# A change to a kernel

A Trainium2 kernel in Tile. Each change is traced through the code before it is run; then its result is given, and at the end why.

## The inputs

From the reference program:

~~~python
D_MODEL = 1024
BATCH = 1
SEQ = 512
DEPTH = 1
D_CONV = 1024
CONV_K = 31
D_RNN = 1280
LRU_HEADS = 16
LRU_BLOCK = D_RNN // LRU_HEADS
LRU_CONV_K = 4
LRU_C = 8.0
D_FF = ((int(math.ceil(8 * D_MODEL / 3)) + 255) // 256) * 256
IN_SPLITS = (2 * D_CONV, D_RNN, D_RNN, D_MODEL, D_MODEL)
D_IN = sum(IN_SPLITS)
EPS = 1e-6
kernel_name = "hybrid_conformer_conv_rglru_gated_block"
_drawn_inputs = setup_inputs
def setup_inputs(seed: int = 0) -> dict:
    key = jax.random.key(seed)
    ks = jax.random.split(key, 32)
    f32 = jnp.float32
    L = DEPTH
    def nrm(k, shape, fan_in, scale=1.0):
        return jax.random.normal(k, shape, f32) * (scale * fan_in ** -0.5)
    def small(k, shape, s=0.02):
        return jax.random.normal(k, shape, f32) * s
    x = jax.random.normal(ks[0], (BATCH, SEQ, D_MODEL), f32)
    a0 = jax.random.uniform(ks[16], (L, D_RNN), f32, 0.9, 0.999)
    lru_lambda = jnp.log(a0) - jnp.log1p(-a0)
    return {
        "x": x,
        "norm1_g": 1.0 + small(ks[1], (L, D_MODEL)),
        "w_in": nrm(ks[2], (L, D_MODEL, D_IN), D_MODEL),
        "b_in": small(ks[3], (L, D_IN)),
        "conv_dw_w": nrm(ks[4], (L, CONV_K, D_CONV), CONV_K),
        "conv_dw_b": small(ks[5], (L, D_CONV)),
        "conv_ln_g": 1.0 + small(ks[6], (L, D_CONV)),
        "conv_ln_b": small(ks[7], (L, D_CONV)),
        "conv_w_out": nrm(ks[8], (L, D_CONV, D_MODEL), D_CONV),
        "conv_b_out": small(ks[9], (L, D_MODEL)),
        "lru_conv_w": nrm(ks[10], (L, LRU_CONV_K, D_RNN), LRU_CONV_K),
        "lru_conv_b": small(ks[11], (L, D_RNN)),
        "lru_wa": nrm(ks[12], (L, LRU_HEADS, LRU_BLOCK, LRU_BLOCK), LRU_BLOCK),
        "lru_ba": small(ks[13], (L, D_RNN)),
        "lru_wx": nrm(ks[14], (L, LRU_HEADS, LRU_BLOCK, LRU_BLOCK), LRU_BLOCK),
        "lru_bx": small(ks[15], (L, D_RNN)),
        "lru_lambda": lru_lambda,
        "lru_w_out": nrm(ks[17], (L, D_RNN, D_MODEL), D_RNN),
        "w_mix_out": nrm(ks[18], (L, D_MODEL, D_MODEL), D_MODEL),
        "norm2_g": 1.0 + small(ks[19], (L, D_MODEL)),
        "ffn_w1": nrm(ks[20], (L, D_MODEL, D_FF), D_MODEL),
        "ffn_w3": nrm(ks[21], (L, D_MODEL, D_FF), D_MODEL),
        "ffn_w2": nrm(ks[22], (L, D_FF, D_MODEL), D_FF),
        "norm_f_g": 1.0 + small(ks[23], (D_MODEL,)),
    }
def setup_inputs(seed=0):
    import zlib
    import numpy as np
    out = dict(_drawn_inputs(seed))
    spreads = {}
    factors = {'norm1_g': 5.179,
     'b_in': 2.971,
     'conv_dw_b': 16.362,
     'conv_ln_g': 40.078,
     'conv_ln_b': 42.212,
     'conv_b_out': 30.379,
     'lru_conv_b': 11.073,
     'lru_ba': 41.321,
     'lru_bx': 35.742,
     'norm2_g': 16.303,
     'norm_f_g': 24.489}
    for name, (base, spread) in spreads.items():
        noise = np.random.default_rng([zlib.crc32(name.encode()), seed]).standard_normal(out[name].shape)
        drawn = base * np.exp(spread * noise) if base else spread * noise
        out[name] = __import__('jax').numpy.asarray(drawn.astype(out[name].dtype))
    for name, factor in factors.items():
        out[name] = (out[name] * factor).astype(out[name].dtype)
    return out
~~~

## The kernel

This version passes the check below.

~~~python
from contextlib import ExitStack
import concourse.bass as bass
import concourse.tile as tile
from concourse import mybir
from concourse.masks import make_identity
from concourse._compat import with_exitstack
F32 = mybir.dt.float32
F32R = mybir.dt.float32r
AF = mybir.ActivationFunctionType
ALU = mybir.AluOpType
P = 128
T = 512
D = 1024
DC = 1024
DR = 1280
DF = 2816
KC = 31
KL = 4
EPS = 1e-6
LRU_C = 8.0
NH, HB = 16, 80
NT = T // P
ND = D // P
NR = DR // P
NF = DF // P
PAIRS, SINGLES, ROWT, SHORT = 18, 24, 10, 4
RAW = 4
HL = 5
AHEAD = 4
WARM = 12
ROWS = [
    ("norm1_g", 8), ("b_in", 52), ("conv_dw_b", 8), ("conv_ln_g", 8), ("conv_ln_b", 8),
    ("conv_b_out", 8), ("lru_conv_b", 10), ("lru_ba", 10), ("lru_bx", 10),
    ("lru_lambda", 10), ("norm2_g", 8), ("lru_conv_w", 40),
    ("conv_dw_w", 248),
]
def gate_pieces():
    out = []
    for j in range(5):
        lo, hi = P * j, P * (j + 1)
        heads = range(lo // HB, (hi - 1) // HB + 1)
        main, runs, blocks = [], [], []
        at = 0 if j % 2 else 16 * j
        for h in heads:
            c0, c1 = max(lo, HB * h), min(hi, HB * (h + 1))
            main.append((c0 - lo, c1 - c0, c0 - lo, c1 - c0, h, c0 - HB * h, c0 - HB * h))
            for r0, r1 in ((HB * h, c0), (c1, HB * (h + 1))):
                if r1 > r0:
                    assert r0 // P == (r1 - 1) // P
                    runs.append((at, r1 - r0, r0 // P, r0 % P))
                    blocks.append((at, r1 - r0, c0 - lo, c1 - c0, h, r0 - HB * h, c0 - HB * h))
                    at += r1 - r0
        out.append((main, runs, blocks, at if j % 2 else 96))
    return out
@with_exitstack
def tile_block(ctx, tc, a, out):
    nc = tc.nc
    pool = lambda name, bufs, **k: ctx.enter_context(tc.tile_pool(name=name, bufs=bufs, **k))
    consts = pool("consts", 1)
    raws = pool("raws", RAW)
    hls = pool("hls", HL)
    pairs = pool("pairs", PAIRS)
    psum = pool("psum", 6, space=bass.MemoryType.PSUM)
    psum2 = pool("psum2", 2, space=bass.MemoryType.PSUM)
    def tiles(tag, bufs):
        p_ = pool(tag, bufs)
        return lambda name, dtype=F32: p_.tile([P, T], dtype, tag=tag, name=name)
    longt, rowst, shortt = tiles("long", SINGLES), tiles("rows", ROWT), tiles("short", SHORT)
    def pairt(name, dtype=F32R):
        return pairs.tile([P, 2, T], dtype, tag="pair", name=name)
    def bank(name):
        return psum.tile([P, T], F32, tag="mm", name=name)
    def bank2(name):
        return psum2.tile([P, T], F32, tag="cv", name=name)
    vec, act, pe, pool_e = nc.vector, nc.scalar, nc.tensor, nc.gpsimd
    def sub(eng, o, x, y):
        eng.tensor_tensor(out=o, in0=x, in1=y, op=ALU.subtract)
    def split_to(h, l, full, eng, copy=act.copy):
        copy(h, full)
        sub(eng, l, full, h.bitcast(F32))
        return h, l
    def split(name, full, eng, p_=None, copy=act.copy):
        p_ = p_ or pairt(name)
        return split_to(p_[:, 0, :], p_[:, 1, :], full, eng, copy)
    chunks = []
    held = {}
    emitted = [0]
    def wchunk(key, src, kt, cols, where="hl"):
        chunks.append((key, src, kt, cols, where))
    def emit_chunk():
        key, src, kt, cols, where = chunks[emitted[0]]
        emitted[0] += 1
        n = kt * cols
        raw = raws.tile([P, 1024], F32, tag="raw", name=f"raw_{key}")
        rv = raw[:, :n]
        if callable(src):
            src(raw)
        else:
            nc.sync.dma_start(rv.rearrange("p (k n) -> p k n", k=kt), src)
        if where == "hl":
            hl = hls.tile([P, 2, 1024], F32R, tag="hl", name=f"hl_{key}")
            h, l = split_to(hl[:, 0, :n], hl[:, 1, :n], rv, pool_e)
            held[key] = (h.rearrange("p (k n) -> p k n", k=kt), l.rearrange("p (k n) -> p k n", k=kt))
        else:
            held[key] = [
                split_to(longt(f"{key}h{i}", F32R), longt(f"{key}l{i}", F32R), rv[:, i * T : (i + 1) * T], pool_e)
                for i in range(2)
            ]
    def emit_to(n):
        while emitted[0] < min(len(chunks), n):
            emit_chunk()
    def weights(key):
        i = next(i for i, c in enumerate(chunks) if c[0] == key)
        emit_to(i + 1 + AHEAD)
        return held.pop(key)
    w_in = a["w_in"][0].rearrange("(k p) n -> p k n", p=P)
    def w_in_chunk(m):
        wchunk(f"in{m}", w_in[:, :, m * P : (m + 1) * P], ND, P)
    GLU, RX, RG, GA, GB = 0, 16, 26, 36, 44
    GATES = [(0, 1), (2, 3), (4,), (5, 6), (7, 8), (9,)]
    pieces = gate_pieces()
    def gate_src(js):
        def load(raw):
            pool_e.memset(raw, 0.0)
            v = raw.rearrange("p (j g e n) -> p j g e n", j=2, g=2, e=2)
            for i, j in enumerate(js):
                main, runs, blocks, rows = pieces[j % 5]
                for gi, name in enumerate(("lru_wa", "lru_wx")):
                    for ei, blk in ((0, main), (1, blocks)):
                        for r, nr, c, ncol, h, hr, hc in blk:
                            nc.sync.dma_start(v[r : r + nr, i, gi, ei, c : c + ncol], a[name][0, h + 8 * (j // 5), hr : hr + nr, hc : hc + ncol])
        return load
    def gate_chunk(i):
        wchunk(f"gate{i}", gate_src(GATES[i]), 1, 1024)
    for j in range(8):
        w_in_chunk(GLU + j)
        w_in_chunk(GLU + 8 + j)
    ORDER = [("rx", j) for j in range(6)]
    ORDER += [("g", 0), ("rx", 6), ("g", 1), ("rx", 7), ("g", 2), ("rx", 8), ("rx", 9), ("gb", 0), ("gb", 1)]
    ORDER += [("g", 3), ("g", 4), ("g", 5), ("gb", 2), ("gb", 3)] + [("rg", j) for j in range(10)]
    ORDER += [("gb", j) for j in range(4, 8)] + [("ga", j) for j in range(8)]
    for kind, j in ORDER:
        if kind == "g":
            gate_chunk(j)
        else:
            w_in_chunk({"rx": RX, "rg": RG, "gb": GB, "ga": GA}[kind] + j)
    lru_out = a["lru_w_out"][0].rearrange("(k p) n -> p k n", p=P)
    for j in range(8):
        for hf in range(2):
            wchunk(f"lo{j}_{hf}", lru_out[:, 5 * hf : 5 * hf + 5, j * P : (j + 1) * P], 5, P)
    conv_out = a["conv_w_out"][0].rearrange("(k p) n -> p k n", p=P)
    for j in range(8):
        wchunk(f"co{j}", conv_out[:, :, j * P : (j + 1) * P], ND, P)
    LAST = 4
    mix = a["w_mix_out"][0].rearrange("(k p) (o n) -> p k o n", p=P, o=1)
    for k in range(8):
        wchunk(f"mx{k}", mix[:, k, :, :], 1, D, "hl" if k < 8 - LAST else "long")
    w1 = a["ffn_w1"][0].rearrange("(k p) n -> p k n", p=P)
    w3 = a["ffn_w3"][0].rearrange("(k p) n -> p k n", p=P)
    for j in range(NF):
        wchunk(f"f1_{j}", w1[:, :, j * P : (j + 1) * P], ND, P)
        wchunk(f"f3_{j}", w3[:, :, j * P : (j + 1) * P], ND, P)
    w2 = a["ffn_w2"][0].rearrange("(k p) (o n) -> p k o n", p=P, o=1)
    for k in range(NF):
        wchunk(f"f2_{k}", w2[:, k, :, :], 1, D)
    n_rows = sum(n for _, n in ROWS)
    n_first = ROWS[0][1] + ROWS[1][1]
    par = consts.tile([P, n_rows], F32, name="par")
    row_at = lambda c: (0, c) if c < n_first else (1 + (c - n_first) // P, (c - n_first) % P)
    at, col, parts = 0, {}, []
    for name, n in ROWS:
        col[name] = at
        src = a[name]
        src = src.rearrange("l k (c p) -> (l k c) p", p=P) if len(src.shape) == 3 else src.rearrange("l (c p) -> (l c) p", p=P)
        done = 0
        while done < n:
            m = min(n - done, P - row_at(at + done)[1])
            parts.append((at + done, m, src[done : done + m, :]))
            done += m
        at += n
    rowt = [longt(f"rows{b}") for b in range(row_at(n_rows - 1)[0] + 1)]
    def load_rows(i):
        lo, m, src = parts[i]
        b, r = row_at(lo)
        nc.sync.dma_start(rowt[b][r : r + m, :P], src)
    x_nat = a["x"].rearrange("b (t p) d -> p (b t) d", p=P)
    xt = [[rowst(f"x{t}{h}") for h in range(2)] for t in range(NT)]
    def load_x(t):
        for h in range(2):
            nc.sync.dma_start(xt[t][h], x_nat[:, t, h * T : (h + 1) * T])
    eps_t = consts.tile([P, 1], F32, name="eps_t")
    vec.memset(eps_t, EPS)
    warm = consts.tile([P, 1], F32, name="warm")
    act.activation(warm, eps_t, AF.Sqrt)
    ident = consts.tile([P, P], F32, name="ident")
    make_identity(nc, ident)
    ones = consts.tile([P, P], F32, name="ones")
    vec.memset(ones, 1.0)
    wp = bank2("warm")
    for _ in range(WARM):
        pe.matmul(wp[:, :P], ones, ones, start=True, stop=True)
    first = [i for i, (lo, _, _) in enumerate(parts) if lo < n_first]
    load_x(0)
    for i in first:
        load_rows(i)
    load_x(1)
    emit_to(1)
    def rows_turned(c0, c1):
        pt = bank2(f"par_ps{c0}")
        for c in range(c0, c1, P):
            m = min(P, c1 - c)
            pe.transpose(pt[:, c - c0 : c - c0 + m], rowt[row_at(c)[0]][:m, :P], ident[:m, :m])
        vec.tensor_copy(par[:, c0:c1], pt[:, : c1 - c0])
    def pc(name, i):
        return par[:, col[name] + i : col[name] + i + 1]
    rows_turned(0, n_first)
    def mm3(ps, ws, xs):
        n = 3 * len(ws)
        i = 0
        for (wh, wl), (xh, xl) in zip(ws, xs):
            for l, r in ((wh, xh), (wh, xl), (wl, xh)):
                pe.matmul(ps, l, r, start=i == 0, stop=i == n - 1)
                i += 1
    def w_tiles(key, kt):
        h, l = weights(key)
        return [(h[:, k, :], l[:, k, :]) for k in range(kt)]
    stats = consts.tile([P, 3 * NT, 3], F32, name="stats")
    n_stats = [0]
    def rstd_of(halves, junk, between=None):
        i = n_stats[0]
        n_stats[0] += 1
        ss, r = stats[:, i, :2], stats[:, i, 2:3]
        act.activation(junk[0], halves[0], AF.Square, accum_out=ss[:, 0:1])
        vec.tensor_scalar(out=ss[:, 0:1], in0=ss[:, 0:1], scalar1=1.0 / D, scalar2=EPS, op0=ALU.mult, op1=ALU.add)
        if between:
            between()
        act.activation(junk[1], halves[1], AF.Square, accum_out=ss[:, 1:2])
        act.activation(r, ss[:, 1:2], AF.Sqrt, scale=1.0 / D, bias=ss[:, 0:1])
        vec.reciprocal(r, r)
        return r
    def turn_half(name, rows, gname, dest, hf, bk):
        cs = slice(hf * 256, hf * 256 + 256)
        for c0 in range(0, ND, 2):
            ps = bk[c0 // 2 % len(bk)](f"{name}{hf}{c0}")
            for c in (c0, c0 + 1):
                pc_ = ps[:, (c - c0) * 256 : (c - c0) * 256 + 256]
                for t in range(2):
                    src = rows[2 * hf + t][c // 4][:, (c % 4) * P : (c % 4 + 1) * P]
                    pe.transpose(pc_[:, t * P : (t + 1) * P], src, ident)
            for c in (c0, c0 + 1):
                pc_ = ps[:, (c - c0) * 256 : (c - c0) * 256 + 256]
                g = pc(gname, c)
                h, l = dest[c][:, 0, cs], dest[c][:, 1, cs]
                act.activation(h, pc_, AF.Copy, scale=g)
                vec.scalar_tensor_tensor(out=l, in0=pc_, scalar=g, in1=h.bitcast(F32), op0=ALU.mult, op1=ALU.subtract)
    def parts_of(pair_tiles, cs=slice(0, T)):
        return [(p_[:, 0, cs], p_[:, 1, cs]) for p_ in pair_tiles]
    h1p = [pairt(f"h1{c}") for c in range(ND)]
    def norm1_rows(t):
        junk = [shortt(f"n1j{t}{h}") for h in range(2)]
        r = rstd_of(xt[t], junk)
        for h in range(2):
            vec.tensor_scalar(out=xt[t][h], in0=xt[t][h], scalar1=r, scalar2=None, op0=ALU.mult)
    HALVES = [slice(0, 256), slice(256, 512)]
    EARLY = 2
    norm1_rows(0)
    norm1_rows(1)
    turn_half("tx", xt, "norm1_g", h1p, 0, [bank])
    emit_to(2)
    load_x(2)
    load_x(3)
    norm1_rows(2)
    norm1_rows(3)
    emit_to(4)
    for i in range(len(parts)):
        if i not in first:
            load_rows(i)
    early = [(m, w_tiles(f"in{m}", ND), bank(f"z{m}")) for j in range(EARLY) for m in (GLU + j, GLU + 8 + j)]
    for i, (m, ws, ps) in enumerate(early):
        if i == 2:
            turn_half("tx", xt, "norm1_g", h1p, 1, [bank2, bank])
            rows_turned(n_first, n_rows)
        mm3(ps[:, HALVES[0]], ws, parts_of(h1p, HALVES[0]))
    for m, ws, ps in early:
        mm3(ps[:, HALVES[1]], ws, parts_of(h1p, HALVES[1]))
    h1 = parts_of(h1p)
    lam = par[:, col["lru_lambda"] : col["lru_lambda"] + NR]
    sm = consts.tile([P, 6, NR], F32, name="sm")
    ab, e, s, s2, po, c4 = (sm[:, i, :] for i in range(6))
    vec.tensor_scalar(out=e, in0=lam, scalar1=-1.0, scalar2=None, op0=ALU.mult)
    vec.tensor_tensor(out=ab, in0=lam, in1=e, op=ALU.max)
    vec.tensor_scalar(out=c4, in0=e, scalar1=0.0, scalar2=None, op0=ALU.max)
    act.activation(e, ab, AF.Exp, scale=-1.0)
    vec.tensor_scalar(out=s, in0=e, scalar1=2.0, scalar2=None, op0=ALU.add)
    vec.reciprocal(s, s)
    vec.tensor_tensor(out=s, in0=s, in1=e, op=ALU.mult)
    vec.tensor_tensor(out=s2, in0=s, in1=s, op=ALU.mult)
    n_terms = 9
    vec.tensor_scalar(out=po, in0=s2, scalar1=1.0 / (2 * n_terms - 1), scalar2=1.0 / (2 * n_terms - 3), op0=ALU.mult, op1=ALU.add)
    for k in range(n_terms - 3, -1, -1):
        vec.tensor_tensor(out=po, in0=po, in1=s2, op=ALU.mult)
        vec.tensor_scalar(out=po, in0=po, scalar1=1.0 / (2 * k + 1), scalar2=None, op0=ALU.add)
    vec.tensor_tensor(out=po, in0=po, in1=s, op=ALU.mult)
    vec.scalar_tensor_tensor(out=c4, in0=po, scalar=2.0, in1=c4, op0=ALU.mult, op1=ALU.add)
    c8 = consts.tile([P, NR], F32, name="c8")
    vec.tensor_scalar(out=c8, in0=c4, scalar1=-LRU_C / 2, scalar2=None, op0=ALU.mult)
    vec.tensor_scalar(out=c4, in0=c4, scalar1=-LRU_C / 4, scalar2=None, op0=ALU.mult)
    bh = consts.tile([P, 2, NR], F32, name="bh")
    for g, name in enumerate(("lru_ba", "lru_bx")):
        vec.tensor_scalar(out=bh[:, g, :], in0=par[:, col[name] : col[name] + NR], scalar1=0.5, scalar2=None, op0=ALU.mult)
    def b_in(m):
        return pc("b_in", m)
    ready = {m: ps for m, _, ps in early}
    def in_mm(m):
        if m in ready:
            return ready.pop(m)
        ws = w_tiles(f"in{m}", ND)
        ps = bank(f"z{m}")
        mm3(ps, ws, h1)
        return ps
    u = []
    un = []
    def dw(c, s):
        return pc("conv_dw_w", (KC - 1 - s) * 8 + c)
    def beside():
        tot = None
        for c0 in range(0, 8, 2):
            while len(u) < c0 + 2:
                yield
            cs = (c0, c0 + 1)
            acc = {}
            for c in cs:
                acc[c] = bank2(f"cv{c}")
                act.activation(acc[c], u[c], AF.Identity, scale=dw(c, 0), bias=pc("conv_dw_b", c))
            for s in range(1, KC):
                for c in cs:
                    vec.scalar_tensor_tensor(out=acc[c][:, s:], in0=u[c][:, : T - s], scalar=dw(c, s), in1=acc[c][:, s:], op0=ALU.mult, op1=ALU.add)
                    yield
            for c in cs:
                act.copy(u[c], acc[c])
                yield
        uc = u
        def column_mean(name, tot, scale):
            ps = bank2(f"{name}p")
            pe.matmul(ps, ones, tot, start=True, stop=True)
            o = rowst(f"{name}m")
            act.activation(o, ps, AF.Copy, scale=scale)
            return o
        tot = rowst("lnmt")
        vec.tensor_tensor(out=tot, in0=uc[0], in1=uc[1], op=ALU.add)
        for c in range(2, 8):
            yield
            vec.tensor_tensor(out=tot, in0=tot, in1=uc[c], op=ALU.add)
        yield
        mean = column_mean("lnm", tot, 1.0 / DC)
        yield
        tot = rowst("lnvt")
        for c in range(8):
            sub(vec, uc[c], uc[c], mean)
            q = tot if c == 0 else shortt(f"sq{c}")
            act.activation(q, uc[c], AF.Square)
            yield
            if c:
                vec.tensor_tensor(out=tot, in0=tot, in1=q, op=ALU.add)
                yield
        rs = column_mean("lnv", tot, 1.0 / DC)
        act.activation(rs, rs, AF.Sqrt, bias=eps_t)
        vec.reciprocal(rs, rs)
        for _ in range(5):
            yield
        for c in range(8):
            vec.tensor_tensor(out=uc[c], in0=uc[c], in1=rs, op=ALU.mult)
            yield
            act.activation(uc[c], uc[c], AF.Silu, scale=pc("conv_ln_g", c), bias=pc("conv_ln_b", c))
            un.append(split(f"un{c}", uc[c], vec))
            yield
    side = beside()
    def run_beside(n):
        for _ in range(n):
            next(side, None)
    for j in range(8):
        pv = in_mm(GLU + j)
        if j > 1:
            run_beside(6)
        pg = in_mm(GLU + 8 + j)
        sg = shortt(f"sg{j}")
        act.activation(sg, pg, AF.Sigmoid, bias=b_in(GLU + 8 + j))
        uj = longt(f"u{j}")
        vec.scalar_tensor_tensor(out=uj, in0=pv, scalar=b_in(GLU + j), in1=sg, op0=ALU.add, op1=ALU.mult)
        u.append(uj)
        run_beside(6)
    xb, xbp = [], []
    def rx(j):
        ps = in_mm(RX + j)
        z = shortt(f"rx{j}")
        act.activation(z, ps, AF.Identity, bias=b_in(RX + j))
        o = longt(f"xb{j}")
        lw = lambda s: pc("lru_conv_w", (KL - 1 - s) * NR + j)
        act.activation(o, z, AF.Identity, scale=lw(0), bias=pc("lru_conv_b", j))
        for s in range(1, KL):
            vec.scalar_tensor_tensor(out=o[:, s:], in0=z[:, : T - s], scalar=lw(s), in1=o[:, s:], op0=ALU.mult, op1=ALU.add)
        xb.append(o)
        p_ = pairt(f"xb{j}")
        split(f"xb{j}", o, vec, p_, vec.tensor_copy)
        xbp.append(p_)
        ext_in(j)
    ext = {}
    def ext_in(i):
        g5, i5 = i - i % 5, i % 5
        for j5 in range(5):
            for at_, nr, tl, r0 in pieces[j5][1]:
                if tl == i5:
                    key = (g5, j5 if j5 % 2 else 0)
                    if key not in ext:
                        ext[key] = pairt(f"ext{g5}{key[1]}")
                    nc.sync.dma_start(ext[key][at_ : at_ + nr, :, :].bitcast(F32), xbp[i][r0 : r0 + nr, :, :].bitcast(F32))
    hs = xb
    def gates(i):
        js = GATES[i]
        hv, lv = (v.rearrange("p o (j g e n) -> p (o j) g e n", j=2, g=2, e=2) for v in weights(f"gate{i}"))
        for q, j in enumerate(js):
            j5 = j % 5
            rows = pieces[j5][3]
            et = ext[(j - j5, j5 if j5 % 2 else 0)]
            xp = parts_of([xbp[j]]) + [(et[:rows, 0, :], et[:rows, 1, :])]
            th = []
            for g in range(2):
                ps = bank(f"g{j}_{g}")
                mm3(ps, [(hv[:, q, g, 0, :], lv[:, q, g, 0, :]), (hv[:rows, q, g, 1, :], lv[:rows, q, g, 1, :])], xp)
                t_ = (shortt if g else rowst)(f"th{j}_{g}")
                act.activation(t_, ps, AF.Tanh, scale=0.5, bias=bh[:, g, j : j + 1])
                th.append(t_)
            E = rowst(f"ea{j}")
            act.activation(E, th[0], AF.Exp, scale=c8[:, j : j + 1], bias=c8[:, j : j + 1])
            act.activation(th[0], th[0], AF.Tanh, scale=c4[:, j : j + 1], bias=c4[:, j : j + 1])
            vec.scalar_tensor_tensor(out=E, in0=E, scalar=1.0, in1=th[0], op0=ALU.add, op1=ALU.mult)
            vec.scalar_tensor_tensor(out=th[0], in0=E, scalar=2.0, in1=E, op0=ALU.add, op1=ALU.mult)
            vec.scalar_tensor_tensor(out=xb[j], in0=th[1], scalar=1.0, in1=xb[j], op0=ALU.add, op1=ALU.mult)
            vec.tensor_scalar(out=E, in0=E, scalar1=1.0, scalar2=None, op0=ALU.add)
            rec.append((j, E, th[0]))
    rec = []
    def recur():
        for _, _, m2 in rec:
            act.activation(m2, m2, AF.Sqrt, scale=-0.25)
        for j, A, mu in rec:
            vec.tensor_tensor(out=mu, in0=xb[j], in1=mu, op=ALU.mult)
            vec.tensor_tensor_scan(xb[j], A, mu, 0.0, op0=ALU.mult, op1=ALU.add)
        rec.clear()
    sgb, sga = [None] * 8, [None] * 8
    def sig(base, j, dest, name):
        ps = in_mm(base + j)
        dest[j] = longt(f"{name}{j}")
        act.activation(dest[j], ps, AF.Sigmoid, bias=b_in(base + j))
    y = []
    def rg(j):
        ps = in_mm(RG + j)
        gl = shortt(f"gl{j}")
        act.activation(gl, ps, AF.Gelu_apprx_tanh, bias=b_in(RG + j))
        vec.tensor_tensor(out=gl, in0=hs[j], in1=gl, op=ALU.mult)
        y.append(split(f"y{j}", gl, pool_e))
    for kind, j in ORDER:
        if kind == "rx":
            rx(j)
            run_beside(3)
        elif kind == "g":
            gates(j)
            run_beside(1)
            if j % 3 == 2:
                recur()
        elif kind == "rg":
            rg(j)
            run_beside(5)
        elif kind == "gb":
            sig(GB, j, sgb, "sgb")
            run_beside(7)
        else:
            sig(GA, j, sga, "sga")
            run_beside(7)
    for j in range(8):
        ws = w_tiles(f"lo{j}_0", 5) + w_tiles(f"lo{j}_1", 5)
        ps = bank(f"yb{j}")
        mm3(ps, ws, y)
        vec.tensor_tensor(out=sgb[j], in0=ps, in1=sgb[j], op=ALU.mult)
        run_beside(8)
    yb = sgb
    run_beside(1000)
    m = []
    for j in range(8):
        ws = w_tiles(f"co{j}", ND)
        ps = bank(f"ya{j}")
        mm3(ps, ws, un)
        o = sga[j]
        vec.scalar_tensor_tensor(out=o, in0=ps, scalar=pc("conv_b_out", j), in1=o, op0=ALU.add, op1=ALU.mult)
        vec.tensor_tensor(out=o, in0=o, in1=yb[j], op=ALU.add)
        m.append(split(f"m{j}", o, vec))
    def token_banks(name):
        return [[(bank if t < 3 else bank2)(f"{name}{t}{h}") for h in range(2)] for t in range(NT)]
    def token_mm(po_, n_k, k, x_, w_, t, h):
        xh, xl = (v[:, t * P : (t + 1) * P] for v in x_[k])
        wh, wl = w_[h]
        for i, (l_, r_) in enumerate(((xh, wh), (xh, wl), (xl, wh))):
            pe.matmul(po_[t][h], l_, r_, start=k == 0 and i == 0, stop=k == n_k - 1 and i == 2)
    def w_halves(key):
        w_ = weights(key)
        if isinstance(w_, list):
            return w_
        return [tuple(v[:, 0, h * T : (h + 1) * T] for v in w_) for h in range(2)]
    x2 = [[rowst(f"x2{t}{h}") for h in range(2)] for t in range(NT)]
    for t in range(NT):
        for h in range(2):
            nc.sync.dma_start(x2[t][h], x_nat[:, t, h * T : (h + 1) * T])
    pm = token_banks("mx")
    for k in range(8 - LAST):
        w_ = w_halves(f"mx{k}")
        for t in range(NT):
            for h in range(2):
                token_mm(pm, 8, k, m, w_, t, h)
    wm = [w_halves(f"mx{k}") for k in range(8 - LAST, 8)]
    h2p = [pairt(f"h2{c}") for c in range(ND)]
    xs = []
    def mix_rows(t):
        for h in range(2):
            for i in range(LAST):
                token_mm(pm, 8, 8 - LAST + i, m, wm[i], t, h)
            vec.tensor_tensor(out=x2[t][h], in0=pm[t][h], in1=x2[t][h], op=ALU.add)
        sc = [longt(f"xs{t}{h}") for h in range(2)]
        r = rstd_of(x2[t], sc)
        for h in range(2):
            vec.tensor_scalar(out=sc[h], in0=x2[t][h], scalar1=r, scalar2=None, op0=ALU.mult)
        xs.append(sc)
    for t in range(3):
        mix_rows(t)
    turn_half("th", xs, "norm2_g", h2p, 0, [bank])
    mix_rows(3)
    g = []
    def ffn_out(j, p1, p3):
        s_ = shortt(f"si{j}")
        act.activation(s_, p1, AF.Silu)
        vec.tensor_tensor(out=s_, in0=s_, in1=p3, op=ALU.mult)
        if j < PAIRS - ND:
            g.append(split(f"gg{j}", s_, vec))
        else:
            g.append(split_to(longt(f"gg{j}h", F32R), longt(f"gg{j}l", F32R), s_, vec))
    wf = [(w_tiles(f"f1_{j}", ND), w_tiles(f"f3_{j}", ND)) for j in range(EARLY)]
    pf = [(bank(f"f1_{j}"), bank(f"f3_{j}")) for j in range(EARLY)]
    for hf in range(2):
        if hf:
            turn_half("th", xs, "norm2_g", h2p, 1, [bank2])
        for j in range(EARLY):
            for w_, p_ in zip(wf[j], pf[j]):
                mm3(p_[:, HALVES[hf]], w_, parts_of(h2p, HALVES[hf]))
    h2 = parts_of(h2p)
    for j in range(EARLY):
        ffn_out(j, *pf[j])
    for j in range(EARLY, NF):
        p1, p3 = bank(f"f1_{j}"), bank(f"f3_{j}")
        mm3(p1, w_tiles(f"f1_{j}", ND), h2)
        mm3(p3, w_tiles(f"f3_{j}", ND), h2)
        ffn_out(j, p1, p3)
    gf = pairt("gf", F32)
    nc.sync.dma_start(gf.rearrange("p a n -> p (a n)"), a["norm_f_g"].partition_broadcast(P))
    po_ = token_banks("o")
    for k in range(NF - LAST):
        w_ = w_halves(f"f2_{k}")
        for t in range(NT):
            for h in range(2):
                token_mm(po_, NF, k, g, w_, t, h)
    wl_ = [w_halves(f"f2_{k}") for k in range(NF - LAST, NF)]
    o_nat = out.rearrange("b (t p) d -> p (b t) d", p=P)
    for t in range(NT):
        def sums(h):
            for i in range(LAST):
                token_mm(po_, NF, NF - LAST + i, g, wl_[i], t, h)
            vec.tensor_tensor(out=x2[t][h], in0=po_[t][h], in1=x2[t][h], op=ALU.add)
        o = [shortt(f"of{t}{h}") for h in range(2)]
        def between():
            vec.tensor_tensor(out=x2[t][0], in0=x2[t][0], in1=gf[:, 0, :], op=ALU.mult)
            sums(1)
        sums(0)
        r = rstd_of(x2[t], o, between)
        act.activation(o[0], x2[t][0], AF.Copy, scale=r)
        vec.scalar_tensor_tensor(out=o[1], in0=x2[t][1], scalar=r, in1=gf[:, 1, :], op0=ALU.mult, op1=ALU.mult)
        for h in range(2):
            nc.sync.dma_start(o_nat[:, t, h * T : (h + 1) * T], o[h])
_INS = [
    "x", "norm1_g", "w_in", "b_in", "conv_dw_w", "conv_dw_b", "conv_ln_g", "conv_ln_b",
    "conv_w_out", "conv_b_out", "lru_conv_w", "lru_conv_b", "lru_wa", "lru_ba", "lru_wx",
    "lru_bx", "lru_lambda", "lru_w_out", "w_mix_out", "norm2_g", "ffn_w1", "ffn_w3", "ffn_w2",
    "norm_f_g",
]
_OUTS = [((1, T, D), "float32")]
def kernel(**inputs):
    import numpy as _np
    import concourse.bacc as _bacc
    import concourse.tile as _tile
    from concourse import mybir as _mybir
    from concourse.bass_utils import run_bass_kernel_spmd as _run
    nc = _bacc.Bacc("TRN2", target_bir_lowering=False, num_devices=1)
    arrays, args = {}, {}
    for name in _INS:
        arr = _np.ascontiguousarray(inputs[name])
        arrays[f"in_{name}_dram"] = arr
        args[name] = nc.dram_tensor(f"in_{name}_dram", arr.shape, _mybir.dt.from_np(arr.dtype), kind="ExternalInput").ap()
    outs = [
        nc.dram_tensor(f"out_{i}_dram", shape, _mybir.dt.from_np(_np.dtype(dtype)), kind="ExternalOutput").ap()
        for i, (shape, dtype) in enumerate(_OUTS)
    ]
    with _tile.TileContext(nc) as tc:
        tile_block(tc, args, outs[0])
    r = _run(nc, [arrays], core_ids=[0])
    return r.results[0]["out_0_dram"]
~~~

## The check

Each version is built for the chip and then run in the instruction-level simulator with its race detector on. The run must end, and the outputs must be finite and agree with the reference within bounds. A version can fail by a data race, a semaphore race, a deadlock, NaN or inf, wrong values, a read of memory that it has not written, or a refusal by the build. The simulator fills memory that was never written with NaN and refuses most reads of bytes that still belong to an earlier tile. Tile gives a tile its slot at its first write; tiles of one tag take their slots in the order in which the code first writes them, while other ready work may be reordered; a deadlock over slots is found when the kernel is built.

## Change 1, to the kernel above

~~~diff
--- before.py
+++ after.py
@@ -109,9 +109,9 @@
     def emit_to(n):
         while emitted[0] < min(len(chunks), n):
             emit_chunk()
-    def weights(key):
+    def weights(key, ahead=AHEAD):
         i = next(i for i, c in enumerate(chunks) if c[0] == key)
-        emit_to(i + 1 + AHEAD)
+        emit_to(i + 1 + ahead)
         return held.pop(key)
     w_in = a["w_in"][0].rearrange("(k p) n -> p k n", p=P)
     def w_in_chunk(m):
@@ -204,7 +204,6 @@
     for i in first:
         load_rows(i)
     load_x(1)
-    emit_to(1)
     def rows_turned(c0, c1):
         pt = bank2(f"par_ps{c0}")
         for c in range(c0, c1, P):
@@ -213,16 +212,17 @@
         vec.tensor_copy(par[:, c0:c1], pt[:, : c1 - c0])
     def pc(name, i):
         return par[:, col[name] + i : col[name] + i + 1]
-    rows_turned(0, n_first)
-    def mm3(ps, ws, xs):
+    def mm3(ps, ws, xs, lo_last=False):
         n = 3 * len(ws)
         i = 0
-        for (wh, wl), (xh, xl) in zip(ws, xs):
-            for l, r in ((wh, xh), (wh, xl), (wl, xh)):
-                pe.matmul(ps, l, r, start=i == 0, stop=i == n - 1)
-                i += 1
-    def w_tiles(key, kt):
-        h, l = weights(key)
+        three = [((wh, xh), (wh, xl), (wl, xh)) for (wh, wl), (xh, xl) in zip(ws, xs)]
+        if lo_last:
+            three = [q[:2] for q in three] + [q[2:] for q in three]
+        for l, r in (q for qs in three for q in qs):
+            pe.matmul(ps, l, r, start=i == 0, stop=i == n - 1)
+            i += 1
+    def w_tiles(key, kt, ahead=AHEAD):
+        h, l = weights(key, ahead)
         return [(h[:, k, :], l[:, k, :]) for k in range(kt)]
     stats = consts.tile([P, 3 * NT, 3], F32, name="stats")
     n_stats = [0]
@@ -263,26 +263,38 @@
             vec.tensor_scalar(out=xt[t][h], in0=xt[t][h], scalar1=r, scalar2=None, op0=ALU.mult)
     HALVES = [slice(0, 256), slice(256, 512)]
     EARLY = 2
-    norm1_rows(0)
-    norm1_rows(1)
-    turn_half("tx", xt, "norm1_g", h1p, 0, [bank])
-    emit_to(2)
-    load_x(2)
-    load_x(3)
-    norm1_rows(2)
-    norm1_rows(3)
-    emit_to(4)
-    for i in range(len(parts)):
-        if i not in first:
-            load_rows(i)
-    early = [(m, w_tiles(f"in{m}", ND), bank(f"z{m}")) for j in range(EARLY) for m in (GLU + j, GLU + 8 + j)]
-    for i, (m, ws, ps) in enumerate(early):
-        if i == 2:
-            turn_half("tx", xt, "norm1_g", h1p, 1, [bank2, bank])
-            rows_turned(n_first, n_rows)
-        mm3(ps[:, HALVES[0]], ws, parts_of(h1p, HALVES[0]))
-    for m, ws, ps in early:
-        mm3(ps[:, HALVES[1]], ws, parts_of(h1p, HALVES[1]))
+    EARLY_IN = [(GLU + j + 8 * o) for j in range(EARLY) for o in range(2)]
+    early = []
+    def early_mm(i, hf):
+        m = EARLY_IN[i]
+        if hf == 0:
+            early.append((m, w_tiles(f"in{m}", ND, 0), bank(f"z{m}")))
+        _, ws, ps = early[i]
+        mm3(ps[:, HALVES[hf]], ws, parts_of(h1p, HALVES[hf]), lo_last=hf == 0)
+    ET = mybir.EngineType
+    with tc.manual_schedule(engines={ET.PE, ET.Activation, ET.DVE}):
+        norm1_rows(0)
+        norm1_rows(1)
+        rows_turned(0, n_first)
+        emit_to(1)
+        turn_half("tx", xt, "norm1_g", h1p, 0, [bank])
+        emit_to(2)
+        load_x(2)
+        load_x(3)
+        norm1_rows(2)
+        norm1_rows(3)
+        emit_to(4)
+        for i in range(len(parts)):
+            if i not in first:
+                load_rows(i)
+        early_mm(0, 0)
+        early_mm(1, 0)
+        turn_half("tx", xt, "norm1_g", h1p, 1, [bank2, bank])
+        early_mm(2, 0)
+        early_mm(3, 0)
+        rows_turned(n_first, n_rows)
+        for i in range(4):
+            early_mm(i, 1)
     h1 = parts_of(h1p)
     lam = par[:, col["lru_lambda"] : col["lru_lambda"] + NR]
     sm = consts.tile([P, 6, NR], F32, name="sm")
~~~

### Trace

1. The hunks, in the diff's order.
   - `weights(key, ahead=AHEAD)`: the prefetch depth becomes an argument. It touches `chunks`, `emitted`, `held`, and tags `raw`, `hl` and, for the chunks registered with `"long"`, `long`.
   - `emit_to(1)` leaves the place after `load_x(1)`.
   - `rows_turned(0, n_first)` leaves its place. `mm3` gains `lo_last`, which reorders the products of one PSUM group. `w_tiles` passes `ahead` through.
   - The prologue becomes `EARLY_IN`, `early` and `early_mm`, inside `tc.manual_schedule(engines={ET.PE, ET.Activation, ET.DVE})`. It touches tags `mm`, `cv`, `short`, `hl`, `raw`, `rows` and `long`, and the tiles `par`, `h1p`, `stats` and `ident`.

2. Prefetch depth. Does every early key exist in `held` when popped? `EARLY_IN` is built as j=0: 0, 8; j=1: 1, 9. Chunks are registered `in0, in8, in1, in9, in2, in10, ...`, so the early chunks have indices 0 to 3. `emit_to(1)`, `emit_to(2)` and `emit_to(4)` have all run before `early_mm(0, 0)`. `weights("in9", 0)` asks for `emit_to(4)`, which does nothing, and `held.pop(key)` finds the pair. All other callers leave `ahead` at 4.

3. Slots of `hl` (5) and `raw` (4) afterwards. Chunks 0 to 3 hold `hl` slots 0 to 3 until the half-1 products are done.
   - The next weight request is `in2`, index 4, since z0, z8, z1 and z9 come from `ready`. It calls `emit_to(9)` and emits chunks 4 to 8.
   - Chunk 4 takes slot 4. Chunks 5 to 8 reuse slots 0 to 3, whose last readers are the `early_mm(i, 1)` matmuls, all earlier in the code.
   - Five live chunks, 4 to 8, fit five slots exactly, and `in2` can be used and freed. Chunk 9 then replaces chunk 4.
   - The four raw tiles are free once the ACT copy and the GpSimd subtract have read them, and neither waits for a later matmul. The count closes.

4. `mm3` with `lo_last`. For 8 weight pairs, `three` has 8 entries of 3. After the split it is 8 entries of 2 followed by 8 of 1, 24 in all, and `n = 3 * len(ws)` is 24.
   - i=0 is (wh0, xh0) with start; i=15 is (wh7, xl7); i=16 is (wl0, xh0); i=23 is (wl7, xh7) with stop.
   - `q[:2]` and `q[2:]` are tuples of (l, r) pairs, so the flattening unpacks correctly. The same 24 products are summed in another order, which costs only fp32 rounding.
   - With `lo_last=False` the flattening gives the old order. In `gates` there are 2 weights and 2 inputs, so six products, and the order is unchanged there too.

5. Does the start of half 1 damage half 0 in the same bank? The Trainium skill's PSUM page says `first_mm` clears the written bits of the whole bank over the written quadrants, and leaves the data. `early_mm(i, 0)` runs its 24 products to the end before `early_mm(i, 1)` begins, for each i. The half-0 columns are complete sums by then and get no further matmul. Half 1 has its own start on columns 256 to 511. TensorE matmuls finish in program order by the skill's TensorE page, so no open group is broken.

6. Reads moved against writes.
   - `turn_half(..., 0, ...)` reads `pc("norm1_g", c)`, columns 0 to 7 of `par`. `rows_turned(0, n_first)` writes columns 0 to 59 and stands before it.
   - That transpose reads `rowt[0][:60, :P]`, filled by `load_rows` for the `first` parts before the block. `ident` is also made before.
   - `early_mm(0, 0)` and `early_mm(1, 0)` read `h1p[:, :, 0:256]`, written by the first `turn_half`. `early_mm(i, 1)` reads columns 256 to 511, written by the second, which stands before `early_mm(2, 0)`.
   - Half 1 uses rows `xt[2]` and `xt[3]`, loaded and normalised before it.
   - `rows_turned(n_first, n_rows)` turns 428 - 60 = 368 columns, within one 512-column bank. Its rows come from `load_rows(i)` for the rest, called earlier in the block.
   - First uses of columns from 60 on, such as `lru_lambda`, come after the block. Every read has an earlier writer under the same name.

7. PSUM slots in code order, the place where a fixed order could form a cycle. Tag `mm`, 6 slots: tx00, tx02, tx04, tx06 take 0 to 3; z0 takes 4; z8 takes 5.
   - The second `turn_half` alternates `[bank2, bank]`: c0=0 uses `cv`, c0=2 `mm`, c0=4 `cv`, c0=6 `mm`. The two `mm` tiles reuse slots 0 and 1.
   - z1 and z9 take slots 2 and 3. Only z0, z8, z1 and z9 live on.
   - The reused slots wait for the ACT and DVE reads of the first `turn_half`, which come earlier in each engine's order.
   - Tag `cv`, 2 slots: warm, par_ps0, tx1 c0=0, tx1 c0=4, par_ps60. Each reuse waits for reads or writes that stand earlier in the code. No cycle appears.

8. Fixed engine order across the three engines and the two left free. ACT runs the squares and roots of rows 0 and 1, the copy of chunk 0, the half-0 evacuations, the copy of chunk 1, rows 2 and 3, the copies of chunks 2 and 3, then the half-1 evacuations.
   - Can an ACT copy wait on something behind it? Its raw DMA needs a raw slot; four exist and four chunks are used, so none waits.
   - `load_x(2)` and `load_x(3)` write 4 of 8 `xt` tiles, with 10 `rows` slots, so those DMAs need no release.
   - `short` has 4 slots. The junk tiles of rows 2 and 3 reuse those of rows 0 and 1, written by earlier ACT squares only.
   - The GpSimd subtract for the low half follows the ACT copy, and PE waits on it only in the matmuls. ACT and DVE never wait on a matmul of z inside the block. Every dependency points backward in code order, so running the code sequentially satisfies them all.

9. Does fixing the order remove synchronisation? The printed lines contain no explicit semaphores. Tile makes the waits from tracked accesses, and nothing in the diff bypasses tiles or enters a critical section. The ACT and DVE reads of one bank in `turn_half` are still ordered by the `h` dependency and Tile's bank tracking. The behaviour of `manual_schedule` itself is not printed; its name and the `EngineType` members are a residual build risk only.

10. Operand legality. No operand form is new: `ps[:, HALVES[hf]]`, `w_tiles` slices and transposes keep their shapes and memories. `early` is filled with (m, ws, ps) for four entries before `ready = {m: ps for m, _, ps in early}`.

11. Weighing. No read loses its writer, the sums hold the same products, and all slot waits point backward. The riskiest new item is the pinned order across three engines around the `mm` reuse in the second `turn_half`. It closes because the first `turn_half`'s reads stand before it on ACT and DVE. The remaining doubt is the unseen scheduling block. The forecast is that the version passes.

Verdict before the run: it passes the check (chance of passing: 86 in 100).

### Result

The version passed the check.

## Why change 1 passed

A near version deadlocked:

~~~text
DeadlockException: Deadlock detected!
Tile hl_in10_280 (needed by I-281, InstTensorCopy from kernel.py::79) is waiting for a slot of tag 'hl' of pool 'hls' (bufs=5); all of that tag's slots are held by hl_in0_159, hl_in1_227, hl_in2_250, hl_in8_200, hl_in9_232.
Tile par_ps60_404 (needed by I-405, InstMatmult from kernel.py::211) is waiting for a slot of tag 'cv' of pool 'psum2' (bufs=2); all of that tag's slots are held by tx10_308, tx14_326.
Tile raw_in12_592 (needed by I-593, InstDMACopy from kernel.py::99) is waiting for a slot of tag 'raw' of pool 'raws' (bufs=4); all of that tag's slots are held by raw_in10_278, raw_in11_374, raw_in3_344, raw_in4_556.
[cut]
~~~

From that version to this one:

~~~diff
--- before.py
+++ after.py
@@ -110,7 +110,7 @@
         while emitted[0] < min(len(chunks), n):
             emit_chunk()
-    def weights(key):
+    def weights(key, ahead=AHEAD):
         i = next(i for i, c in enumerate(chunks) if c[0] == key)
-        emit_to(i + 1 + AHEAD)
+        emit_to(i + 1 + ahead)
         return held.pop(key)
     w_in = a["w_in"][0].rearrange("(k p) n -> p k n", p=P)
@@ -222,6 +222,6 @@
             pe.matmul(ps, l, r, start=i == 0, stop=i == n - 1)
             i += 1
-    def w_tiles(key, kt):
-        h, l = weights(key)
+    def w_tiles(key, kt, ahead=AHEAD):
+        h, l = weights(key, ahead)
         return [(h[:, k, :], l[:, k, :]) for k in range(kt)]
     stats = consts.tile([P, 3 * NT, 3], F32, name="stats")
@@ -269,5 +269,5 @@
         m = EARLY_IN[i]
         if hf == 0:
-            early.append((m, w_tiles(f"in{m}", ND), bank(f"z{m}")))
+            early.append((m, w_tiles(f"in{m}", ND, 0), bank(f"z{m}")))
         _, ws, ps = early[i]
         mm3(ps[:, HALVES[hf]], ws, parts_of(h1p, HALVES[hf]), lo_last=hf == 0)
~~~

The change pins the order of PE, ACT and DVE inside `tc.manual_schedule`, so a copy that must wait for a slot stops everything behind it on its engine. The tag that decides is `hl`, with 5 slots. The four early weights stay held until `early_mm(i, 1)`, and those matmuls need the second `turn_half`.

`w_tiles(f"in{m}", ND, 0)` keeps it right. With `ahead` 0 the four requests ask for at most `emit_to(4)`, already done, so only `in0`, `in8`, `in1` and `in9` take slots in the block: 4 of 5.

In the near version the depth was 4. `early_mm(0, 0)` called `emit_to(5)` and put `in2` in the fifth slot; `early_mm(1, 0)` called `emit_to(6)` and put the copy of `in10` ahead of the second `turn_half` in code order. The message shows that: `hl_in10_280` waits while `in0, in1, in2, in8, in9` hold all five slots. Its copy, I-281, stands before the evacuations of `tx10` and `tx14`, which hold both `cv` slots, one of which `par_ps60_404` needs. The half-1 matmuls that would free `in0` lie behind those evacuations, so the wait closes on itself. The message gives the slots; that the order is pinned comes from the code's `manual_schedule`.

On a chip. No chip run of this version is shown, and a pass in the simulator leaves that open.

The trace in hindsight. The forecast was right. Steps 2 and 3 decided it: the early requests emit nothing, and four chunks hold `hl` slots 0 to 3 of 5.

Step 8 tested ACT copies only against raw slots; the tag that deadlocks nearby is `hl`. Its "ACT and DVE never wait on a matmul of z inside the block" is false indirectly: the second `turn_half`'s transposes stand on PE behind `early_mm(0, 0)` and `early_mm(1, 0)`, and its evacuations wait for them. The waits still point backward.

Step 11 names the `mm` reuse as riskiest; the near run points to `hl`. The doubt about `manual_schedule` building is settled by the pass. Its unseen code was a guess.

To carry over. When a block pins engine order, count how many slots of each tag the prefetch inside it takes before the instructions that free them, and keep copies on the pinned engines that need a further slot behind those instructions or out of the block.
